# A change to a kernel

A Trainium2 kernel in raw Bass. Each change is traced through the code before it is run; then its result is given, and at the end why.

## The inputs

From the reference program:

~~~python
D_MODEL = 1024
BATCH = 1
SEQ = 128
DEPTH = 2
DEC_BATCH = 1
DEC_SEQ = 256
PAST_LEN = 128
GRID_W = 64
ROPE_BASE = 10000.0
EPS = 1e-6
Q_BLOCK = 128
MLA_HEADS = 8
MLA_NOPE = 64
MLA_ROPE = 32
MLA_V = 64
MLA_Q_RANK = 384
MLA_KV_RANK = 256
GQA_HEADS = 8
GQA_KV_HEADS = 2
GQA_DIM = 64
DIFF_HEADS = 4
DIFF_DIM = 64
DIFF_V = 2 * DIFF_DIM
N_EXPERTS = 16
EXPERT_FF = 1024
CAPACITY_FACTOR = 2
N_BRANCH = 3
IN_SIZES = (MLA_Q_RANK, MLA_KV_RANK, MLA_ROPE,
            GQA_HEADS * GQA_DIM, GQA_KV_HEADS * GQA_DIM, GQA_KV_HEADS * GQA_DIM,
            DIFF_HEADS * 2 * DIFF_DIM, DIFF_HEADS * 2 * DIFF_DIM, DIFF_HEADS * DIFF_V,
            D_MODEL, D_MODEL, D_MODEL)
IN_COLS = sum(IN_SIZES)
kernel_name = 'hybrid_diffusion_mla_gqa_diffattn_ec_step'
~~~

The reference program's inputs, by name, type and shape:

~~~text
x_prompt: float32 [1, 128, 1024]
x_sample: float32 [1, 256, 1024]
cache_mla_ckv: float32 [1, 2, 128, 256]
cache_mla_kpe: float32 [1, 2, 128, 32]
cache_gqa_k: float32 [1, 2, 128, 2, 64]
cache_gqa_v: float32 [1, 2, 128, 2, 64]
cache_diff_k: float32 [1, 2, 128, 4, 128]
cache_diff_v: float32 [1, 2, 128, 4, 128]
c: float32 [1, 1024]
c_ctx: float32 [1024]
w_ada: float32 [2, 1024, 6144]
b_ada: float32 [2, 6144]
norm1: float32 [2, 1024]
norm2: float32 [2, 1024]
w_in: float32 [2, 1024, 6048]
mla_q_norm: float32 [2, 384]
mla_kv_norm: float32 [2, 256]
mla_w_uq: float32 [2, 384, 768]
mla_w_uk: float32 [2, 256, 8, 64]
mla_w_uv: float32 [2, 256, 8, 64]
gqa_q_norm: float32 [2, 64]
gqa_k_norm: float32 [2, 64]
diff_lam_q1: float32 [2, 64]
diff_lam_k1: float32 [2, 64]
diff_lam_q2: float32 [2, 64]
diff_lam_k2: float32 [2, 64]
diff_subln: float32 [2, 128]
w_br_mla: float32 [2, 512, 1024]
w_br_gqa: float32 [2, 512, 1024]
w_br_diff: float32 [2, 512, 1024]
w_out: float32 [2, 1024, 1024]
w_router: float32 [2, 1024, 16]
w_gate: float32 [2, 16, 1024, 1024]
w_up: float32 [2, 16, 1024, 1024]
w_down: float32 [2, 16, 1024, 1024]
final_norm: float32 [1024]
~~~

## The kernel

This version passes the check below. Parts that the changes do not touch are left out, as marked.

~~~python
from contextlib import ExitStack
import math
import numpy as np
import concourse.bass as bass
from concourse import mybir
F32 = mybir.dt.float32
ALU = mybir.AluOpType
ACT = mybir.ActivationFunctionType
AX = mybir.AxisListType.X
P = 128
D = 1024
KC = D // P
DEPTH = 2
NT = 3
# ... lines 15 to 19 left out
NE, FF = 16, 1024
# ... lines 21 to 24 left out
SLOTS = 8
# ... lines 26 to 31 left out
ALL_EXP = NE * EXP_UNITS
GE = 4
NG = NE // GE
# ... lines 35 to 37 left out
G_K, G_V = 512, 640
D_K, D_V = 512, 1024
C_ID = 0
C_ONE = C_ID + P
C_COS = C_ONE + P
C_IOTA = C_COS + 2 * 192
C_LAM = C_IOTA + CAP_S
C_W = C_LAM + 2 * DEPTH
def lam_init(layer):
    return 0.8 - 0.6 * math.exp(-0.3 * layer)
def constants():
    c = np.zeros((P, C_W), np.float32)
    c[:, C_ID:C_ID + P] = np.eye(P)
    c[:, C_ONE:C_ONE + P] = 1.0
    token = np.arange(2 * P)
    axes = ((token // 64).astype(np.float32), (token % 64).astype(np.float32))
    at = C_COS
    tables = []
    for width in (64, 32):
        half = width // 4
        freqs = (np.float32(10000.0) ** (-np.arange(half, dtype=np.float32) / np.float32(half))).astype(np.float32)
        cos, sin = [], []
        for pos in axes:
            ang = (pos[:, None] * freqs[None, :]).astype(np.float32)
            co, si = np.cos(ang), np.sin(ang)
            cos += [co, co]
            sin += [-si, si]
        tables += [np.concatenate(cos, 1), np.concatenate(sin, 1)]
    table = np.concatenate(tables, 1).astype(np.float32)
    for t in range(2):
        c[:, at + 192 * t:at + 192 * (t + 1)] = table[t * P:(t + 1) * P]
    c[:, C_IOTA:C_IOTA + CAP_S] = np.arange(1, CAP_S + 1)
    for layer in range(DEPTH):
        c[:, C_LAM + 2 * layer] = lam_init(layer)
        c[:, C_LAM + 2 * layer + 1] = 1.0 - lam_init(layer)
    return c
class Signal:
    def __init__(self, handle, per, base):
        self.s, self.per, self.base = handle, per, base
    def at(self, layer, n):
        return layer * self.per + (n + self.base)
    def in_group(self, layer, g, n):
# ... lines 80 to 134 left out
LATE = (1, 2, 0)
USERS += [("out", t, h) for t in LATE for h in range(2)]
# ... lines 137 to 147 left out
def user_banks():
    fill_of = {u: (i, len(FILL[i]) - k) for i in range(NJ) for k, u in enumerate(FILL[i])}
    bank, before, latest, holder = [], [], {6: -2, 7: -1}, {}
    for n, user in enumerate(USERS):
# ... lines 152 to 156 left out
        bank.append(b)
        before.append(holder.get(b))
        latest[b], holder[b] = n, n
    return bank, before
# ... lines 161 to 166 left out
    on = [USER_AT[u] for u in FILL[i] if BANK[USER_AT[u]] == b]
# ... lines 168 to 180 left out
def placed(extra):
# ... lines 182 to 190 left out
    for layer in range(DEPTH):
        two = sorted(range(0, RING, 2), key=lambda i: min(last.get(i, i - SLOTS), last.get(i + 1, i - SLOTS)))
# ... lines 193 to 195 left out
        turn = [n % SLOTS for n in range(whole)] + [4]
        turn += [(5, 0, 1, 2, 4, 3)[n % RING] for n in range(len(body) - len(turn))]
        for unit, n in zip(body, turn):
            put(layer, [unit], [ring[n]])
        at = [place[layer, u][0] for u in body[-RING:]]
# ... lines 201 to 205 left out
        turn = sooner + later + last_open if layer + 1 == DEPTH else sooner + last_open + later
        for slot in (sooner + later if layer + 1 < DEPTH else turn) + turn:
# ... lines 208 to 211 left out
        turn = sorted(pairs + [[11], [12], [16]], key=lambda group: max(turn.index(slot) for slot in group))
        n = 0
        while experts:
            slots = turn[n % len(turn)]
# ... lines 216 to 229 left out
def packed_attention(w):
    out = np.zeros((DEPTH, ATT_UNITS, P, SLOT), np.float32)
# ... lines 232 to 236 left out
    for n, unit in enumerate(PLAN):
        kind, u = unit[0], unit[1]
        two = slice(2 * u, 2 * u + 2)
        if kind == "ada":
            part = w_ada[:, unit[2], :, u]
        elif kind in ("scale2", "gain2"):
            c = 1024 * (kind == "gain2")
            part = w_ada[:, two, :, 2, c:c + 1024].transpose(0, 2, 1, 3)
        elif kind == "c0":
            part = w_in[:, :, two, 0:ZA_W]
        elif kind == "c1":
            part = w_in[:, :, two, ZA_W:ZA_W + ZG_W]
        elif kind == "c2":
            c = ZA_W + ZG_W + 768 * (u // 4)
            part = w_in[:, :, 2 * (u % 4):2 * (u % 4) + 2, c:c + 768]
        elif kind == "uq":
            part = w_uq[:, :, two]
        elif kind.startswith("gate"):
            c = ATT + D * int(kind[4]) + 256 * u
            part = w_in[:, :, :, c:c + 256]
        elif kind.startswith("br"):
# ... lines 258 to 263 left out
def packed_experts(w):
    parts = [w[n].reshape(DEPTH, NE, 4, 2, P, D).transpose(0, 1, 2, 4, 3, 5) for n in ("w_gate", "w_up", "w_down")]
    units = np.stack(parts, 2).reshape(DEPTH, ALL_EXP, P, SLOT)
    out = np.zeros((DEPTH, ALL_EXP, P * SLOT), np.float32)
# ... lines 268 to 274 left out
def packed_vectors(w):
    out = np.zeros((DEPTH, P, VEC_W), np.float32)
# ... lines 277 to 279 left out
    at = 0
    for name in ("mla_q_norm", "mla_kv_norm", "gqa_q_norm", "gqa_k_norm", "diff_lam_q1", "diff_lam_q2", "diff_lam_k1",
                 "diff_lam_k2"):
        at = put(at, w[name][:, None, :])
    at = put(at, w["w_router"].reshape(DEPTH, KC, P, NE).transpose(0, 2, 1, 3).reshape(DEPTH, P, KC * NE))
    put(at, w["diff_subln"][:, :, None])
    at = VECS["cached"]
    for name in ("mla_ckv", "mla_kpe", "gqa_k", "gqa_v", "diff_k", "diff_v"):
        at = put(at, w["cache_" + name][0].reshape(DEPTH, P, -1))
    for name in ("mla_w_uk", "mla_w_uv"):
        at = put(at, w[name].reshape(DEPTH, 2, P, 512).transpose(0, 2, 1, 3).reshape(DEPTH, P, 1024))
# ... lines 291 to 298 left out
def backbone(nc, a):
    ctx = ExitStack()
    with ctx:
        arena = ctx.enter_context(nc.sbuf_tensor("arena", [P, 36800], F32))
        ring = ctx.enter_context(nc.sbuf_tensor("ring", [P, SLOTS, SLOT], F32))
        PS = ctx.enter_context(nc.psum_tensor("banks", [P, 8, BF], F32))
        def at(start, *shape):
            n = int(np.prod(shape))
            v = arena[:, start:start + n]
            names = "abcd"[:len(shape)]
            if len(shape) == 1:
                return v
            return v.rearrange(f"p ({' '.join(names)}) -> p {' '.join(names)}",
                               **{x: s for x, s in zip(names, shape)})
# ... lines 313 to 332 left out
        XN2 = at(9696, NT, D)
# ... lines 334 to 352 left out
        AFT = at(8576, TOK)[0:NE]
        G2 = at(33536, BF)
        WK = at(26080, TOK)[0:NE]
        SN = at(26464, TOK)[0:NE]
        XG = [at(12768, KC * GE * CAP + XW - CAP), at(26080, KC * GE * CAP + XW - CAP)]
        AFF = at(30720, NT, NE)
        POS = at(30768, NT, NE)
        LG = at(30816, NT, NE)
# ... lines 361 to 366 stand in the diff
        GNK = at(31104, KVR)
        GGQ = at(31360, 64)
        GGK = at(31424, 64)
        GNS, VEC, CTX, UKVS = at(30720, 768), at(34688 + C_W, 385), at(26080, 1568), at(15840, SLOT)
# ... lines 371 to 376 left out
        CST = at(34688, C_W)
        o = 34688 + C_W
        LAMV = at(o, 4, 64)
        WR = at(o + 256, KC, NE)
# ... lines 381 to 384 left out
        RS = at(o + 568, 3)
# ... lines 386 to 395 left out
        WA = at(o, 2, KC, NE)
        WB = at(o + 668, 2, NE)
        WB2 = at(o + 700, NE)[0:2]
        LAM = at(o + 798, 1)
        LIC = at(o + 799, 2)
        WARM = at(o + 720, 5)
        KPR = at(o + 801, 2, ROPE)
        SC = at(o + 866, KC, 32)
        NR = at(o + 1122, P)
        COLS = at(o + 1250, DEPTH, 64)
        assert o + 1250 + DEPTH * 64 <= 36800
        IDT = CST[:, C_ID:C_ID + P]
        ONES = CST[:, C_ONE:C_ONE + P]
        IOTA = CST[:, C_IOTA:C_IOTA + CAP_S]
        idle = ring[:, RING:SLOTS].rearrange("p s n -> p (s n)")
        T1, T2, T3, T4 = (idle[:, 4 * HALF * n:4 * HALF * (n + 1)].rearrange("p (k n) -> p k n", k=4) for n in range(4))
        SUMS = [(idle[:, 3072:3584], idle[:, 3584:4096], at(33024, 4 * P)),
                tuple(at(11232 + 4 * P * n, 4 * P) for n in range(3)), tuple(at(6144 + 4 * P * n, 4 * P) for n in range(3))]
        SUMS = [tuple(x.rearrange("p (k n) -> p k n", k=4) for x in s) for s in SUMS]
# ... lines 415 to 423 left out
        def sem(name, per=0, base=0):
            return Signal(ctx.enter_context(nc.semaphore(name)), per, base)
# ... lines 426 to 447 left out
        mod_t = sem("mod_t", 1)
        aa_ok, first_ok = sem("aa_ok", 1), sem("first_ok", 1)
        gain_mm, gain_row = sem("gain_mm", 1), sem("gain_row", 1)
# ... lines 451 to 456 stand in the diff
        sq2_ok, ms2_ok, root2_ok, za_ok = sem("sq2_ok", 1), sem("ms2_ok", 1), sem("root2_ok", 1), sem("za_ok", 1)
        kpe_ok, qrope_ok = sem("kpe_ok", 1), sem("qrope_ok", 1)
        tr_mm, tr_act, tr_dve = sem("tr_mm", 3), sem("tr_act", 1), sem("tr_dve", 2)
# ... lines 460 to 472 left out
        x1_half, x1_ok, silu_ok = sem("x1_half", NT), sem("x1_ok", NT), sem("silu_ok", NE)
# ... lines 474 to 481 left out
        gu_mm = sem("gu_mm", 2 * NE)
        sig_ok, ac_ok, at_mm, at_ok = sem("sig_ok", NE), sem("ac_ok", NE, 1), sem("at_mm", NE, 1), sem("at_ok", NE)
        y_mm, y_ok = sem("y_mm", NE), sem("y_ok", NE, 1)
# ... lines 485 to 499 left out
        def _(sp):
            sp.dma_start(CST, a["constants"]).then_inc(const_in.s, 16)
# ... lines 502 to 512 left out
            for of, units, group, taken in order:
# ... lines 514 to 517 left out
                if unit == ("ada", 0, 2) and l == 0 and of == 0:
# ... lines 519 to 522 left out
                    sp.dma_start(X[:, 0], a["x_prompt"].rearrange("b p d -> (b p) d")).then_inc(x_in.s, 16)
                    sp.dma_start(X[:, 1:3], a["x_sample"].rearrange("b (t p) d -> p (b t) d", p=P)).then_inc(x_in.s, 16)
# ... lines 525 to 559 left out
        def _(pool):
# ... lines 561 to 565 left out
            def rotate(l, z, heads, width, t):
                c0 = C_COS + 192 * t + (0 if width == 64 else 128)
                half = width // 4
                cos = CST[:, c0:c0 + width].rearrange("p (o n) -> p o n", o=1).to_broadcast([P, heads, width])
                sin = CST[:, c0 + width:c0 + 2 * width].rearrange("p (x h n) -> p x h n", x=2, h=2)
# ... lines 571 to 589 left out
            def column_sums(l, f, q):
                if f:
                    pool.wait_ge(user_mm.s, user_mm.at(l, USER_AT["two", 0, q, M4] + 1))
                elif q:
# ... lines 594 to 614 left out
            def weight_sums(l, b, u):
# ... lines 616 to 619 left out
                elif gate_count(b, u) == 1:
                    pool.wait_ge(mod_t.s, mod_t.at(l, 1))
                elif (b, u) == (0, 2):
                    pool.wait_ge(tr_mm.s, tr_mm.at(l, 3))
                    pool.wait_ge(stored_a.s, stored_a.at(l, 32))
                elif (b, u) == (1, 1):
# ... lines 626 to 638 left out
            for l in range(DEPTH):
# ... lines 640 to 726 left out
                pool.wait_ge(gain_row.s, gain_row.at(l, 1))
# ... lines 728 to 739 left out
            pool.tensor_tensor(XN2[:, 0], X[:, 0], FNG, ALU.mult).then_inc(gain_ok.s, 1)
        @block.scalar
        def _(act):
            def norm_root(l, t):
                if l:
                    act.wait_ge(comb_ok.s, comb_ok.at(l, 2 * t - 4))
                nc.scalar.activation(XN[:, t], X[:, t], ACT.Square, accum_out=ST[:, t:t + 1]).then_inc(ss_ok.s, 1)
                act.wait_ge(ms_ok.s, ms_ok.at(l, t + 1))
                nc.scalar.activation(RS[:, t:t + 1], RS[:, t:t + 1], ACT.Sqrt).then_inc(root_ok.s, 1)
            def rows_out_first(l):
                act.wait_ge(ada_mm.s, ada_mm.at(l, 1))
                nc.scalar.copy(ROW0, PS[:, 6] if l == 0 else PS[:, 4]).then_inc(mod_row.s, 1)
            def ht_first_half(l, t):
                act.wait_ge(ht_mm.s, ht_mm.at(l, t + 1))
                for c in range(4):
                    nc.scalar.activation(hT[:, c, P * t:P * t + P], PS[:, 2 * t, P * c:P * c + P], ACT.Identity,
# ... lines 756 to 762 stand in the diff
                act.wait_ge(user_mm.s, user_mm.at(l, n + 1))
                write(PS[:, BANK[n]]).then_inc(user_act.s, 1)
            def exps(l, j):
                kind, _ = JOBS[j]
                for m in range(1 if kind == "mla" else 2):
# ... lines 768 to 773 left out
                    for r, (lo, hi, bank, c) in enumerate(((0, 384, 0, 0), (384, 512, 0, 384), (512, 896, 1, 0))):
                        ins = nc.scalar.activation(PB[:, b, lo:hi], PS[:, 2 * m + bank, c:c + hi - lo], ACT.Exp,
# ... lines 776 to 778 left out
            def prep(l, j):
                kind, i = JOBS[j]
                act.wait_ge(prep_mm.s, prep_mm.at(l, j + 1))
                if kind == "mla":
                    ins = nc.scalar.copy(QM[0:QD, j % 2], PS[0:QD, 5, 0:TOK])
                else:
                    ins = nc.scalar.copy(QP[:, j % 2], PS[:, 5, 0:TOK])
                ins.then_inc(prep_act.s, 1)
            def values(l, j):
# ... lines 788 to 793 left out
                if kind == "mla":
                    ins = nc.scalar.copy(OT0[:, i // 2], ps[:, 0:TOK])
                elif kind == "gqa":
                    if i == 0:
                        act.wait_ge(stored_a.s, stored_a.at(l, 32))
                    ins = nc.scalar.copy(OT1[:, i], ps[:, 0:TOK])
                else:
                    if i == 0:
                        act.wait_ge(stored_g.s, stored_g.at(l, 32))
                    ins = nc.scalar.copy(OT2[:, i], ps[:, 0:TOK])
# ... lines 804 to 807 left out
            def fill(l, key):
                kind = key[0]
                if kind == "c1":
                    user(l, key, lambda ps: nc.scalar.copy(ZG[:, key[1], 384 * key[2]:384 * key[2] + 384],
                                                           ps[:, 0:384]))
                elif kind == "c2":
                    c = 768 * (key[1] // 6) + 384 * (key[1] % 2)
                    user(l, key, lambda ps: nc.scalar.copy(ZD[:, 0, c:c + 384], ps[:, 0:384]))
                elif kind == "gate0":
                    user(l, key, lambda ps: nc.scalar.activation(MG[:, key[1]], ps[:, 0:TOK], ACT.Tanh, scale=0.5))
                elif kind in ("gate", "two"):
                    b, u, m = key[1:]
                    if m in (M5, M1):
# ... lines 821 to 824 left out
                        user(l, key, lambda ps: nc.scalar.copy(PM5 if m == M5 else PM1, ps[:, 0:HALF]))
# ... lines 826 to 832 left out
            for l in range(DEPTH):
# ... lines 834 to 843 left out
                for t in range(NT):
                    for h in range(2):
                        if (t, h) == (0, 1):
                            ht_first_half(l, 2)
                        user(l, ("c0", t, h), lambda ps: nc.scalar.copy(ZA[:, t, 336 * h:336 * h + 336],
# ... lines 849 to 859 left out
                nc.scalar.copy(CQT, PS[:, 0:3, 0:TOK]).then_inc(tr_act.s, 1)
                for t in range(NT):
                    for h in range(2):
                        user(l, ("q", t, h), lambda ps: nc.scalar.copy(QQ[:, t, 384 * h:384 * h + 384],
# ... lines 864 to 867 left out
                for i in range(NJ + 1):
# ... lines 869 to 884 left out
                    if i < NJ:
                        for m in range(2 if JOBS[i][0] == "gqa" else 1):
# ... lines 887 to 890 left out
                            nc.scalar.copy(PT[:, n % 2, 0:384], PS[:, turn_banks(n)[0], 0:384]).then_inc(pt_act.s, 1)
                for key in LAST_GATES:
                    fill(l, key)
                    if key[1:] == (2, 1, M1):
                        act.wait_ge(recd_ok.s, recd_ok.at(l, 1))
# ... lines 896 to 907 stand in the diff
                        of = LG[:, STREAMS[n - 1][0]:STREAMS[n - 1][-1] + 1]
                        nc.scalar.activation(of, of, ACT.Exp).then_inc(aexp_ok.s, 1)
                    if n == 1:
                        nc.scalar.activation(WARM[:, 0:1], AA[:, 1, 0, 0:1], ACT.Sqrt, scale=0.0)
# ... lines 912 to 927 left out
                def gates_out(g):
                    act.wait_ge(dgt_mm.s, dgt_mm.in_group(l, g, 1))
                    nc.scalar.copy(DGT[g % 2], PS[:, 6, 0:TOK]).then_inc(dgt_ok.s, 1)
                gather_out(0)
                for g in range(NG):
                    for e in range(GE):
# ... lines 934 to 943 left out
                        nc.scalar.copy(AT, PS[:, 4].rearrange("p (q n) -> p q n", q=4)).then_inc(at_ok.s, 1)
# ... lines 945 to 949 left out
            nc.scalar.activation(XN[:, 0], XN2[:, 0], ACT.Copy, scale=RS[:, 0:1]).then_inc(prompt_ok.s, 1)
            norm_root(DEPTH, 2)
        @block.vector
        def _(dve):
# ... lines 954 to 958 left out
            def norm_mean(l, t):
                dve.wait_ge(ss_ok.s, ss_ok.at(l, t + 1))
                nc.vector.tensor_scalar(RS[:, t:t + 1], ST[:, t:t + 1], 1.0 / D, EPS, ALU.mult, ALU.add)\
                    .then_inc(ms_ok.s, 1)
            def norm_rows(l, t):
                dve.wait_ge(root_ok.s, root_ok.at(l, t + 1))
                nc.vector.reciprocal(RS[:, t:t + 1], RS[:, t:t + 1]).then_inc(rec_ok.s, 1)
# ... lines 966 to 968 left out
                if l < DEPTH:
                    ins = nc.vector.tensor_scalar(XN[:, t], X[:, t], RS[:, t:t + 1], None, ALU.mult)
                else:
                    ins = nc.vector.scalar_tensor_tensor(out=XN[:, t], in0=X[:, t], scalar=RS[:, t:t + 1], in1=FNG,
# ... lines 973 to 980 left out
            def h2_out(l, n):
                dve.wait_ge(h2_mm.s, h2_mm.at(l, n + 1))
                nc.vector.tensor_copy(H2[:, 4:8].rearrange("p c n -> p (c n)"), PS[:, 2 * min(n, 1) + 1]).then_inc(h2_dve.s, 1)
            def modulation(l, key):
# ... lines 985 to 990 left out
                if key == ("adat", 2):
# ... lines 992 to 994 left out
                    for s in range(2):
                        nc.vector.tensor_tensor(WA[:, s], WR, AA[:, 1, s].rearrange("p (k o) -> p k o", o=1)
                                                .to_broadcast([P, KC, NE]), ALU.mult)
# ... lines 998 to 1023 left out
            def maxima(l, j):
                kind, _ = JOBS[j]
                for m in range(1 if kind == "mla" else 2):
# ... lines 1027 to 1031 left out
                    for r, (w, bank, c) in enumerate(((384, 0, 0), (128, 0, 384), (384, 1, 0))):
                        ins = nc.vector.reduce_max(MX[:, b, r:r + 1], PS[:, 2 * m + bank, c:c + w], AX)
                    link(ins, l)
                    nc.vector.tensor_scalar(NB[:, b], MX[:, b], -SCALE[kind], None, ALU.mult).then_inc(max_ok.s, 1)
            def prep(l, j):
# ... lines 1037 to 1043 left out
                elif kind == "diff":
# ... lines 1045 to 1089 left out
            def product(l, key):
# ... lines 1091 to 1105 left out
                elif m == M6:
                    link(nc.vector.tensor_tensor(PU2, ps, PM1, ALU.add), l)
                    ins = nc.vector.tensor_tensor(PM1, PU2, PM5, ALU.add)
                elif m == M3:
                    dve.wait_ge(user_dve.s, user_dve.at(l, evacuated(USER_AT[key[0], b, u, M6])))
                    ins = nc.vector.tensor_tensor(first[:, HALF:TOK], ps, PM1, ALU.add)
                elif m == M7:
# ... lines 1113 to 1151 left out
            for l in range(DEPTH):
# ... lines 1153 to 1167 left out
                for t in range(NT):
                    for col, w, gain, r in ((0, QR, GNQ, t), (Z_KV, KVR, GNK, 3 + t)):
                        z = ZA[:, t, col:col + w]
                        ins = nc.vector.scalar_tensor_tensor(out=z, in0=z, scalar=R2[:, r:r + 1], in1=gain,
# ... lines 1172 to 1175 left out
                nc.vector.tensor_copy(LIC, CST[:, C_LAM + 2 * l:C_LAM + 2 * l + 2])
# ... lines 1177 to 1190 left out
                for i in range(NJ + 1):
# ... lines 1192 to 1207 left out
                    for key in FILL[i]:
# ... lines 1209 to 1212 left out
                        elif key[0] == "square":
                            mean_square(l, key[1])
                        elif key[0] in ("br0", "br1"):
                            branch(l, key)
                        elif key[0] in ("ada", "adat"):
# ... lines 1218 to 1240 left out
                nc.vector.tensor_copy(WB2, PS[0:2, 4, 0:NE]).then_inc(shift_ok.s, 1)
                for c in range(KC):
                    branch(l, ("br2", c))
                    if c == 0:
                        dve.wait_ge(shift_mm.s, shift_mm.at(l, 2))
                        nc.vector.tensor_copy(WB, PS[:, 4, 32:32 + 2 * NE].rearrange("p (s e) -> p s e", s=2))\
                            .then_inc(shift_ok.s, 1)
                def gain_rows():
                    dve.wait_ge(gain_mm.s, gain_mm.at(l, 1))
                    nc.vector.tensor_tensor(ROW0[:, 0:256], PS[:, 5 if ahead else 4, 0:256], BR[:, BF:BF + 256], ALU.add)\
                        .then_inc(gain_row.s, 1)
# ... lines 1252 to 1256 left out
                def residual(i):
                    t = LATE[i]
                    for h in range(2):
                        n = USER_AT["out", t, h]
                        dve.wait_ge(user_mm.s, user_mm.at(l, n + 1))
                        x = X[:, t, BF * h:BF * h + BF]
# ... lines 1263 to 1268 left out
                        if (i, h) == (1, 0):
                            h2_out(l, 0)
                    if i == 2:
                        positions_out(0)
                        dispatch_part(0, 1, 2).then_inc(early_ok.s, 1)
                        h2_out(l, 2)
                    dve.wait_ge(ss_t.s, ss_t.at(l, i + 1))
                    r = RS[:, t:t + 1]
                    nc.vector.tensor_scalar(r, ST[:, t:t + 1], 1.0 / D, EPS, ALU.mult, ALU.add)\
# ... lines 1278 to 1284 stand in the diff
                    ps = PS[:, 0, 0:nt * NE].rearrange("p (t e) -> p t e", t=nt)
                    lg, st, rs = LG[:, t0:t0 + nt], ST[:, t0:t0 + nt], RS[:, t0:t0 + nt]
                    for n in range(nt):
                        ins = nc.vector.scalar_tensor_tensor(out=lg[:, n], in0=ps[:, n], scalar=rs[:, n:n + 1],
                                                             in1=WB[:, 1 - i], op0=ALU.mult, op1=ALU.add)
                    link(ins, l)
# ... lines 1291 to 1296 stand in the diff
                    nc.vector.tensor_tensor(AFF[:, t0:t0 + nt], lg,
                                            rs.rearrange("p (t o) -> p t o", o=1).to_broadcast([P, nt, NE]),
                                            ALU.mult).then_inc(aff_ok.s, 1)
                def positions(i):
# ... lines 1301 to 1303 left out
                    link(nc.vector.tensor_copy(wk, (PS[0:NE, 2, 0:256], PS[0:NE, 0, 256:384])[i]), l)
# ... lines 1305 to 1312 left out
                def positions_out(i):
                    t0, nt = STREAMS[i][0], len(STREAMS[i])
                    dve.wait_ge(pos_t.s, pos_t.at(l, i + 1))
                    link(nc.vector.tensor_copy(POS[:, t0:t0 + nt], PS[:, 0, 64:64 + nt * NE]
# ... lines 1317 to 1324 left out
                h2_out(l, 1)
# ... lines 1326 to 1363 left out
                for g in range(NG):
# ... lines 1365 to 1387 left out
                    def add(n):
                        t, h = n // 2, n % 2
                        x = X[:, t, BF * h:BF * h + BF]
# ... lines 1391 to 1414 left out
        def _(pe):
# ... lines 1416 to 1420 left out
            def settle(ins):
                if owed:
                    ins.then_inc(used[owed.pop()].s, 1)
                return ins
# ... lines 1425 to 1431 left out
            def turn(out, src, rows=P):
                return pe.transpose(out, src, IDT[0:rows, 0:rows])
            def norm_turn(l, t):
                pe.wait_ge(xn_ok.s, xn_ok.at(l, t + 1))
                for c in range(KC):
                    ins = turn(PS[:, 2 * t + c // 4, P * (c % 4):P * (c % 4) + P], XN[:, t, P * c:P * c + P])
                    if c == 0:
                        settle(ins)
                ins.then_inc(ht_mm.s, 1)
            def h2_turn(l, n):
                pe.wait_ge(x1_half.s, x1_half.at(l, n + 1))
# ... lines 1443 to 1460 stand in the diff
            def affinity_turn(l, i):
                pe.wait_ge(aff_ok.s, aff_ok.at(l, i + 1))
                for n, t in enumerate(STREAMS[i]):
                    ps = (PS[0:NE, 2, P * n:P * n + P], PS[0:NE, 0, 256:384])[i]
                    ins = turn(ps, AFF[:, t])
                ins.then_inc(aff_t.s, 1)
            def position_turn(l, i):
                pe.wait_ge(pos_ok.s, pos_ok.at(l, i + 1))
                apart(pe)
                for n, t in enumerate(STREAMS[i]):
                    ins = turn(PS[:, 0, 64 + NE * n:64 + NE * n + NE], SN[:, P * t:P * t + P], NE)
                ins.then_inc(pos_t.s, 1)
            def ada_block(l, i, k, ps):
                n = arrived(l, "ada", i, k)
                for j in range(4):
                    ins = pe.matmul(ps[32 * j:32 * j + 32], SC[:, k], slots[n][:, BF * j:BF * j + BF],
                                    start=k == 0, stop=k == KC - 1)
                    if j == 0:
                        settle(ins)
# ... lines 1480 to 1491 left out
            def half_ada(l, kind, ps, k):
                n = arrived(l, kind, k // 2)
                for j in range(4):
# ... lines 1495 to 1497 left out
                    if j == 0:
                        settle(ins)
                if k % 2 and k < KC - 1:
                    ins.then_inc(used[n].s, 1)
                elif k % 2:
                    owed.append(n)
                return ins
            def mod_turn(rows, ps):
                for q in range(rows.shape[1] // P):
                    ins = settle(turn(ps[:, P * q:P * q + P], rows[:, P * q:P * q + P]))
                return ins
            def project(l, key, units, stride, width, col, t, last):
                ps = user_bank(l, key)
                for k in range(KC):
# ... lines 1512 to 1518 left out
                    c0 = (k % 2) * stride + col
                    ins = pe.matmul(ps[:, 0:width], hT[:, k, P * t:P * t + P], slots[n][:, c0:c0 + width],
                                    start=k == 0, stop=k == KC - 1)
                    if k == 0:
                        settle(ins)
# ... lines 1524 to 1528 left out
            def gate(l, b, c):
# ... lines 1530 to 1532 left out
                for k in range(KC):
                    ins = pe.matmul(ps[:, 0:TOK], w[:, k, P * (c % 2):P * (c % 2) + P], hT[:, k], start=k == 0,
                                    stop=k == KC - 1)
                    if k == 0:
                        settle(ins)
# ... lines 1538 to 1540 left out
            def product(l, key):
# ... lines 1542 to 1552 left out
                for k in range(4):
                    ins = pe.matmul(ps[:, 0:HALF], lhs[:, k], rhs[:, k], start=k == 0, stop=k == 3)
                    if k == 0:
                        settle(ins)
# ... lines 1557 to 1559 left out
            def two(l, key):
# ... lines 1561 to 1574 left out
                for k in range(4):
                    ins = pe.matmul(ps[:, 0:HALF], lhs[:, k], rhs[k], start=k == 0, stop=k == 3)
                    if k == 0:
                        settle(ins)
# ... lines 1579 to 1587 left out
            def branch(l, b, c):
# ... lines 1589 to 1597 left out
                for k in range(4):
                    ins = pe.matmul(ps[:, 0:TOK], w[:, k, P * (c % 4):P * (c % 4) + P], o[:, k], start=k == 0,
                                    stop=k == 3)
                    if k == 0:
                        settle(ins)
# ... lines 1603 to 1605 left out
            def borrow(l, i, key):
                b = BANK[USER_AT[key]]
                if b < 6 and BEFORE[USER_AT[key]] is None:
# ... lines 1609 to 1611 left out
                    elif b == 4:
# ... lines 1613 to 1615 left out
            def fill(l, key):
# ... lines 1617 to 1620 left out
                elif kind == "c2":
                    half, q = key[1] // 6, key[1] % 2
                    project(l, key, [("c2", 4 * half + u) for u in range(4)], 768, 384, 384 * q, 0, False)
                elif kind == "two":
                    two(l, key)
                elif kind == "gate":
                    product(l, key)
                elif kind == "square":
                    square(l, key)
                elif kind == "gate0":
                    gate(l, 0, key[1])
                elif kind == "ada":
# ... lines 1633 to 1639 left out
                elif kind == "adat":
# ... lines 1641 to 1645 left out
            def prep(l, j):
# ... lines 1647 to 1653 left out
                if kind == "mla":
                    if i % 2 == 0:
                        for c in range(2):
                            settle(pe.matmul(PS[:, 4], UKV[:, 0, c, NOPE * i:NOPE * (i + 2)], CKT[:, c],
# ... lines 1658 to 1660 left out
                    for t in range(NT):
                        ins = turn(PS[0:QD, 5, P * t:P * t + P], QQ[:, t, QD * i:QD * i + QD])
                elif kind == "gqa":
                    if i == 0:
                        pe.wait_ge(gq_ok.s, gq_ok.at(l, 1))
                        for kt, src in enumerate((ZG[:, 0, G_K:G_K + 128], CTX_GK, ZG[:, 1, G_K:G_K + 128],
                                                  ZG[:, 2, G_K:G_K + 128])):
                            settle(turn(PS[:, 4, P * kt:P * kt + P], src))
                    for t in range(NT):
                        ins = turn(PS[:, 5, P * t:P * t + P], ZG[:, t, P * i:P * i + P])
                        if t == 0:
                            settle(ins)
                else:
# ... lines 1674 to 1676 left out
                    for kt, src in enumerate((ZD[:, 0, k0:k0 + P], CTX_DK[:, P * i:P * i + P], ZD[:, 1, k0:k0 + P],
                                              ZD[:, 2, k0:k0 + P])):
                        settle(turn(PS[:, 4, P * kt:P * kt + P], src))
                    for t in range(NT):
                        ins = turn(PS[:, 5, P * t:P * t + P], ZD[:, t, P * i:P * i + P])
                ins.then_inc(prep_mm.s, 1)
            def scores(l, j):
# ... lines 1684 to 1693 left out
                if kind == "mla":
                    q, k = QM[0:QD, b], KT[0:QD, b]
                    settle(pe.matmul(PS[:, 0, 0:384], q[:, P:2 * P], k[:, P:NKEY], start=True, stop=True))
# ... lines 1697 to 1701 left out
                for bank, c0, t0, k0, k1 in ((0, 0, P, P, NKEY), (0, 384, 0, 0, P), (1, 0, 2 * P, P, NKEY)):
                    for m in range(2):
                        r = slice(64 * m, 64 * m + 64)
                        ins = settle(pe.matmul(PS[:, 2 * m + bank, c0:c0 + k1 - k0], q[r, t0:t0 + P], k[r, k0:k1],
                                               start=True, stop=True))
                        if bank == 1:
                            ins.then_inc(score_mm.s, 1)
            def turn_probs(l, j):
                for m in range(2 if JOBS[j][0] == "gqa" else 1):
# ... lines 1711 to 1721 left out
                    elif first == 4:
# ... lines 1723 to 1725 left out
                    settle(turn(PS[:, first, 0:P], p[:, 384:512]))
                    for q, at_q in enumerate((0, 512)):
                        turn(PS[:, first, P * (q + 1):P * (q + 2)], p[:, at_q:at_q + P])
                    for kt in range(1, 3):
                        for q, at_q in enumerate((0, 512)):
                            ins = turn(PS[:, second, 256 * (kt - 1) + P * q:256 * (kt - 1) + P * q + P],
                                       p[:, at_q + P * kt:at_q + P * kt + P])
                    ins.then_inc(pt_mm.s, 1)
            def values(l, j):
# ... lines 1735 to 1742 left out
                for r, (job, m) in enumerate(values_of(j)):
# ... lines 1744 to 1746 left out
                    elif kind == "gqa":
# ... lines 1748 to 1755 left out
                for out, v, pt in heads:
                    settle(pe.matmul(out[:, 0:P], v[0], pt[:, 0:P], start=True, stop=True))
# ... lines 1758 to 1766 left out
            turn(PS[:, 6, 0:16], CR, 16).then_inc(cond_t.s, 1)
            pe.wait_ge(cond_ok.s, 1)
            for l in range(DEPTH):
                if l == 0:
                    ada(0, 0, PS[:, 6]).then_inc(ada_mm.s, 1)
                    pe.wait_ge(vec_in.s, DEPTH * 48)
                    turn(PS[:, 7, 0:P], NR).then_inc(vec_t.s, 1)
# ... lines 1774 to 1787 left out
                for c in range(3):
                    for t in range(NT):
                        ins = turn(PS[:, c, P * t:P * t + P], ZA[:, t, P * c:P * c + P])
                        if (c, t) == (0, 0):
                            settle(ins)
                ins.then_inc(tr_mm.s, 1)
                pe.wait_ge(late_in.s, late_in.at(l, len(VECS) * 16))
                for c in range(2):
                    k0 = Z_KV + P * c
                    for kt, src in enumerate((ZA[:, 0, k0:k0 + P], CTX_CKV[:, P * c:P * c + P], ZA[:, 1, k0:k0 + P],
                                              ZA[:, 2, k0:k0 + P])):
                        ins = turn(PS[:, 3 + c, P * kt:P * kt + P], src)
                ins.then_inc(tr_mm.s, 1)
                pe.wait_ge(kpe_ok.s, kpe_ok.at(l, 1))
                for kt, src in enumerate((ZA[:, 0, Z_PE:Z_PE + ROPE], CTX_KPE, KPR[:, 0], KPR[:, 1])):
                    ins = turn(PS[0:ROPE, 5, P * kt:P * kt + P], src)
# ... lines 1804 to 1818 left out
                for kt in range(4):
                    ps = user_bank(l, ("v", kt))
                    for c in range(2):
                        ins = pe.matmul(ps, CKT[:, c, P * kt:P * kt + P], UKV[:, 1, c], start=c == 0, stop=c == 1)
                        if c == 0:
                            settle(ins)
# ... lines 1825 to 1840 left out
                for key in LAST_GATES:
                    fill(l, key)
                    if key[1:] == (2, 1, M4):
                        pe.wait_ge(aa_ok.s, aa_ok.at(l, 1))
                        for k in range(KC):
                            ins = pe.matmul(PS[0:2, 4, 0:NE], MODC[:, :, 24 + k], WR[:, k], start=k == 0, stop=k == KC - 1)
                            if k == 0:
                                settle(ins)
                        ins.then_inc(shift_mm.s, 1)
                pe.wait_ge(shift_ok.s, shift_ok.at(l, 1))
                for s in range(2):
                    ins = settle(pe.matmul(PS[:, 4, 32 + NE * s:32 + NE * s + NE], IDT[0:2, s:s + 1].to_broadcast([2, P]),
# ... lines 1853 to 1857 left out
                def next_ada(first, last):
                    if l + 1 < DEPTH:
                        for k in range(first, last):
                            ins = ada_block(l + 1, 0, k, PS[:, 4])
                        if last == KC:
                            ins.then_inc(ada_mm.s, 1)
                def gain(first, last):
                    for k in range(first, last):
                        ins = half_ada(l, "gain2", PS[:, 5 if l + 1 < DEPTH else 4], k)
                    if last == KC:
                        ins.then_inc(gain_mm.s, 1)
                if l + 1 < DEPTH:
                    gain(0, KC)
                    pe.wait_ge(shift_ok.s, shift_ok.at(l, 2))
                    next_ada(0, 4)
                pe.wait_ge(user_dve.s, user_dve.at(l, evacuated(USER_AT["br2", KC - 1])))
                def out(ps, t, h, k):
# ... lines 1875 to 1878 left out
                    return settle(ins) if k == 0 else ins
                for t in LATE[:2]:
                    for h in range(2):
                        if (t, h) == (2, 1):
                            h2_turn(l, 0)
                        ps = user_bank(l, ("out", t, h))
# ... lines 1885 to 1915 stand in the diff
                            pe.wait_ge(comb_ok.s, comb_ok.in_group(l, g - 1, 0))
                            pe.wait_ge(dgt_ok.s, dgt_ok.in_group(l, g - 1, 1))
                            pe.wait_ge(disp_ok.s, disp_ok.in_group(l, g, 1))
                        else:
                            pe.wait_ge(early_ok.s, early_ok.at(l, 1))
                            pe.wait_ge(xn_t.s, xn_t.at(l, 2))
                    else:
# ... lines 1923 to 1925 left out
                        elif c >= 6:
                            pe.wait_ge(freed.s, freed.in_group(l, 0, 1))
                    for t in range(1, 3):
                        settle(pe.matmul(gather_bank(g, c)[:, 0:P], XN2[:, t, P * c:P * c + P],
                                         DD[:, t].rearrange("p e s -> p (e s)"), start=t == 1, stop=t == 2))
                def gather_prompt(g, c):
                    pe.matmul(gather_bank(g, c)[:, P:P + GE * CAP_P], XN2[:, 0, P * c:P * c + P], DD[:, 0, :, 0:CAP_P],
                              start=True, stop=True).then_inc(gather_mm.s, 1)
                def gates_turn(g):
                    pe.wait_ge(gated_ok.s, gated_ok.in_group(l, g, 1))
                    pe.wait_ge(gather_act.s, gather_act.in_group(l, g, 4))
                    for t in range(NT):
                        ins = settle(turn(PS[:, 6, P * t:P * t + P], DD[:, t].rearrange("p e s -> p (e s)")))
                    ins.then_inc(dgt_mm.s, 1)
                def wide(g, e, first, u, lhs, bank, done):
                    i = arrived(l, "expert", (g * GE + e) * EXP_UNITS + first + u)
                    for k in range(2 * u, 2 * u + 2):
                        for h in range(2):
                            c0 = (k % 2) * D + BF * h
                            ins = pe.matmul(PS[64 * h:64 * h + 64, bank], lhs(k), slots[i][:, c0:c0 + BF],
                                            start=k == 0, stop=k == KC - 1)
                            if (k, h) == (0, 0):
                                settle(ins)
# ... lines 1949 to 1951 left out
                        ins.then_inc(done.s, 1)
                        owed.append(i)
                for c in range(2):
                    gather_sample(0, c)
# ... lines 1956 to 1966 stand in the diff
                    gather_prompt(0, c)
                if l + 1 < DEPTH:
                    pe.wait_ge(mod_row.s, mod_row.at(l + 1, 1))
                    gather_sample(0, 5)
# ... lines 1971 to 1975 left out
                for g in range(NG):
                    for e in range(GE):
# ... lines 1978 to 1999 left out
                        for q in range(4):
                            ins = turn(PS[:, 4, P * q:P * q + P], AC[:, P * q:P * q + P])
                            if q == 0:
                                settle(ins)
# ... lines 2004 to 2015 left out
                    for n in range(6):
# ... lines 2017 to 2021 left out
                        for c, c1 in ((0, 256), (256, BF)) if n == 0 else ((0, BF),):
                            ins = pe.matmul(combine_bank(g, n)[:, c:c1], w, YS[0 if t else 1][:, BF * h + c:BF * h + c1],
                                            start=True, stop=True)
                            if c1 == 256:
                                settle(ins)
# ... lines 2027 to 2037 left out
def kernel(**inputs):
# ... lines 2039 to 2042 left out
    for name in _INS:
        x = np.ascontiguousarray(inputs[name])
        arrays[f"in_{name}"] = x
        args[name] = nc.dram_tensor(f"in_{name}", x.shape, mybir.dt.from_np(x.dtype), kind="ExternalInput").ap()
    for name, pack, of in (("w_att", packed_attention, _ATT), ("w_exp", packed_experts, _EXP), ("w_vec", packed_vectors, _VEC)):
        x = pack({n: np.asarray(inputs[n]) for n in of})
# ... lines 2049 to 2051 left out
    args["constants"] = nc.dram_tensor("in_constants", (P, C_W), F32, kind="ExternalInput").ap()
# ... lines 2053 to 2058 left out
~~~

## The check

Each version is built for the chip and then run in the instruction-level simulator with its race detector on. The run must end, and the outputs must be finite and agree with the reference within bounds. A version can fail by a data race, a semaphore race, a deadlock, NaN or inf, wrong values, a read of memory that it has not written, or a refusal by the build. The simulator fills memory that was never written with NaN and refuses most reads of bytes that still belong to an earlier tile.

## Change 1, to the kernel above

~~~diff
--- before.py
+++ after.py
@@ -361,6 +361,7 @@
         M8 = at(30864, 8)[0:NE]
         EXTRA = [17888, 19936, 21984, 30976, 6144, 15840, 3072, 1024, 24032]
         H2 = at(0, KC, P)
+        PARTS = at(9504, P)
         FNG = at(11744, D)
         X = at(27648, NT, D)
         GNQ = at(30720, QR)
@@ -451,6 +452,7 @@
         ss_ok, root_ok, ms_ok, xn_ok = sem("ss_ok", NT), sem("root_ok", NT), sem("ms_ok", NT), sem("xn_ok", NT)
         ss_t, root_t, ms_t, xn_t = sem("ss_t", NT), sem("root_t", NT), sem("ms_t", NT), sem("xn_t", NT)
         h2_mm, h2_act, h2_dve = sem("h2_mm", NT), sem("h2_act", NT), sem("h2_dve", NT)
+        h2_half, parts_mm, parts_ok = sem("h2_half", NT), sem("parts_mm", NT), sem("parts_ok", NT)
         ht_mm, ht_act, ht_dve = sem("ht_mm", NT), sem("ht_act", 4 * NT), sem("ht_dve", 4 * NT)
         user_mm = sem("user_mm", len(USERS))
         user_act, user_dve = sem("user_act", N_ACT_USERS), sem("user_dve", N_DVE_USERS)
@@ -756,7 +758,7 @@
                                          scale=AA[:, 0, min(t, 1), c:c + 1], bias=MODC[:, min(t, 1), c:c + 1])\
                         .then_inc(ht_act.s, 1)
             def h2_out(l, n):
-                act.wait_ge(h2_mm.s, h2_mm.at(l, n + 1))
+                act.wait_ge(h2_half.s, h2_half.at(l, n + 1))
                 nc.scalar.copy(H2[:, 0:4].rearrange("p c n -> p (c n)"), PS[:, 2 * min(n, 1)]).then_inc(h2_act.s, 1)
             def user(l, key, write):
                 n = USER_AT[key]
@@ -896,12 +898,17 @@
                         nc.scalar.activation(SQD, SQD, ACT.Sqrt).then_inc(rootd_ok.s, 1)
                 act.wait_ge(aa_ok.s, aa_ok.at(l, 1))
                 for n, t in enumerate(LATE):
+                    if n == 2:
+                        h2_out(l, n)
                     act.wait_ge(x1_ok.s, x1_ok.at(l, n + 1))
                     nc.scalar.activation(XN2[:, t], X[:, t], ACT.Square, accum_out=ST[:, t:t + 1])\
                         .then_inc(ss_t.s, 1)
-                    h2_out(l, n)
+                    if n < 2:
+                        h2_out(l, n)
                     act.wait_ge(ms_t.s, ms_t.at(l, n + 1))
                     nc.scalar.activation(RS[:, t:t + 1], RS[:, t:t + 1], ACT.Sqrt).then_inc(root_t.s, 1)
+                    act.wait_ge(parts_mm.s, parts_mm.at(l, n + 1))
+                    nc.scalar.copy(PARTS, PS[:, 5, 0:P]).then_inc(parts_ok.s, 1)
                     if n >= 1:
                         nc.scalar.activation(WARM[:, n:n + 1], AA[:, 1, 0, 0:1], ACT.Exp, scale=0.0)
                         act.wait_ge(logit_ok.s, logit_ok.at(l, n))
@@ -1278,7 +1285,8 @@
                         .then_inc(ms_t.s, 1)
                     dve.wait_ge(root_t.s, root_t.at(l, i + 1))
                     link(nc.vector.reciprocal(r, r), l)
-                    nc.vector.tensor_scalar(XN2[:, t], X[:, t], r, None, ALU.mult).then_inc(xn_t.s, 1)
+                    if i < 2:
+                        nc.vector.tensor_scalar(XN2[:, t], X[:, t], r, None, ALU.mult).then_inc(xn_t.s, 1)
                 def affinities(i):
                     t0, nt = STREAMS[i][0], len(STREAMS[i])
                     dve.wait_ge(router_mm.s, router_mm.at(l, i + 1))
@@ -1291,6 +1299,8 @@
                     link(nc.vector.reduce_max(st, lg, AX), l)
                     top = st.rearrange("p (t o) -> p t o", o=1).to_broadcast([P, nt, NE])
                     nc.vector.tensor_tensor(lg, lg, top, ALU.subtract).then_inc(logit_ok.s, 1)
+                    if i:
+                        nc.vector.tensor_scalar(XN2[:, 0], X[:, 0], RS[:, 0:1], None, ALU.mult).then_inc(xn_t.s, 1)
                     dve.wait_ge(aexp_ok.s, aexp_ok.at(l, i + 1))
                     link(nc.vector.reduce_sum(st, lg, AX), l)
                     link(nc.vector.reciprocal(rs, st), l)
@@ -1443,18 +1453,34 @@
                 for c in range(KC):
                     if c == 4:
                         pe.wait_ge(x1_ok.s, x1_ok.at(l, n + 1))
-                    ins = settle(turn(PS[:, 2 * min(n, 1) + c // 4, P * (c % 4):P * (c % 4) + P],
-                                      X[:, LATE[n], P * c:P * c + P]))
+                    ins = turn(PS[:, 2 * min(n, 1) + c // 4, P * (c % 4):P * (c % 4) + P], X[:, LATE[n], P * c:P * c + P])
+                    if c == 3:
+                        ins.then_inc(h2_half.s, 1)
+                    elif c < KC - 1:
+                        settle(ins)
                 ins.then_inc(h2_mm.s, 1)
+            def router_parts(l, n):
+                if n:
+                    pe.wait_ge(parts_ok.s, parts_ok.at(l, n))
+                elif l + 1 < DEPTH:
+                    pe.wait_ge(gain_row.s, gain_row.at(l, 1))
+                pe.wait_ge(h2_act.s, h2_act.at(l, n + 1))
+                s = min(LATE[n], 1)
+                for k in range(KC):
+                    if k == 4:
+                        pe.wait_ge(h2_dve.s, h2_dve.at(l, n + 1))
+                    j = 32 * (k % 4)
+                    ins = pe.matmul(PS[j:j + NE, 5, 0:P], WA[:, s, k], H2[:, k], start=k < 4, stop=k >= 4)
+                    if k == 0:
+                        settle(ins)
+                ins.then_inc(parts_mm.s, 1)
             def router(l, n):
-                pe.wait_ge(h2_act.s, h2_act.at(l, n + 1))
-                pe.wait_ge(h2_dve.s, h2_dve.at(l, n + 1))
-                t = LATE[n]
-                bank, col = 0, NE * max(t - 1, 0)
-                for k in range(KC):
-                    ins = pe.matmul(PS[:, bank, col:col + NE], H2[:, k], WA[:, min(t, 1), k],
-                                    start=k == 0, stop=k == KC - 1)
-                    if k == 0:
+                pe.wait_ge(parts_ok.s, parts_ok.at(l, n + 1))
+                col = NE * max(LATE[n] - 1, 0)
+                for j in range(0, P, 32):
+                    ins = pe.matmul(PS[:, 0, col:col + NE], PARTS[j:j + NE], IDT[j:j + NE, j:j + NE], start=j == 0,
+                                    stop=j == 96)
+                    if j == 0:
                         settle(ins)
                 if n:
                     ins.then_inc(router_mm.s, 1)
@@ -1885,31 +1911,40 @@
                         for k in range(KC):
                             ins = out(ps, t, h, k)
                         ins.then_inc(user_mm.s, 1)
-                router(l, 0)
+                router_parts(l, 0)
                 pair = [user_bank(l, ("out", 0, h)) for h in range(2)]
                 for k in range(KC):
                     for h in range(2):
                         ins = out(pair[h], 0, h, k)
                         if k == KC - 1:
                             ins.then_inc(user_mm.s, 1)
+                        if (k, h) == (3, 0):
+                            router(l, 1)
                     if k % 2 and k < KC - 1:
                         ins.then_inc(used[place[l, ("wout", k // 2)][0]].s, 1)
+                    if k == 0:
+                        router(l, 0)
                     if k == 1:
                         h2_turn(l, 1)
                     if k == 2:
-                        router(l, 1)
-                    if k == 3:
+                        router_parts(l, 1)
+                    if k == 5:
                         affinity_turn(l, 0)
                 owed.append(place[l, ("wout", 3)][0])
                 position_turn(l, 0)
                 if l + 1 == DEPTH:
-                    gain(0, 5)
+                    gain(0, 4)
+                else:
+                    next_ada(4, 5)
                 h2_turn(l, 2)
-                if l + 1 < DEPTH:
-                    next_ada(4, 5)
+                router_parts(l, 2)
+                if l + 1 == DEPTH:
+                    gain(4, 6)
                 else:
-                    gain(5, KC)
+                    next_ada(5, 6)
                 router(l, 2)
+                if l + 1 == DEPTH:
+                    gain(6, KC)
                 def gather_sample(g, c):
                     if c < 2:
                         if g:
@@ -1956,11 +1991,12 @@
                 affinity_turn(l, 1)
                 for c in range(2, 5):
                     gather_sample(0, c)
-                next_ada(5, KC)
+                next_ada(6, 7)
                 if l + 1 == DEPTH:
                     pe.wait_ge(gain_row.s, gain_row.at(l, 1))
                     gather_sample(0, 5)
                 position_turn(l, 1)
+                next_ada(7, KC)
                 pe.wait_ge(disp_ok.s, disp_ok.in_group(l, 0, 1))
                 pe.wait_ge(xn_t.s, xn_t.at(l, 3))
                 for c in range(5):
~~~

### Trace

1. Hunks in order.
 - `PARTS = at(9504, P)`: arena columns 9504 to 9631.
 - `h2_half`, `parts_mm`, `parts_ok`: three semaphores, NT each.
 - ACT `h2_out` waits `h2_half` instead of `h2_mm`.
 - ACT LATE loop: the third `h2_out` comes before its Square; a copy of `PS[:, 5, 0:P]` into PARTS is added per trip.
 - DVE: the third `XN2` scaling moves from `residual` into `affinities(1)`.
 - PE `h2_turn`: increments at c == 3 and c == 7, settles elsewhere.
 - PE `router_parts`: bank 5, four 16-partition outputs at 0, 32, 64, 96.
 - PE `router`: four matmuls with K = 16 from PARTS into bank 0.
 - PE order of `router_parts`, `router`, `affinity_turn`, `gain` and `next_ada` changes.

2. PARTS space. Known neighbours are AFT, 8576 to 8959, and `XN2`, from 9696; 9504 to 9631 meets neither. Other names in lines 313 to 352 are left out, so an older tenant cannot be ruled out from print.

3. Can ACT read half of the `h2_turn` output too early? Turns c = 0..3 fill bank 0 (n = 0) or bank 2 (n = 1, 2), and c == 3 carries `h2_half`. The Trainium skill's TensorE page states that MATMULs complete in program order, so c = 0..2 have landed. ACT reads only that bank; c = 4..7 write the next bank. DVE still waits `h2_mm`. No bank is shared by the two engines at that moment.

4. Is H2 overwritten too soon? For n = 1, ACT writes `H2[:, 0:4]` after `h2_half` reaches 2. `h2_turn(l, 1)` follows `router_parts(l, 0)` on PE, and ACT itself waited `parts_mm` 1. DVE waits `h2_mm` 2, later still on PE. Trip n = 2 has the same shape, so the old operands are consumed first.

5. `router_parts` accumulation. k = 0..3 have start=True and write partitions 0-15, 32-47, 64-79, 96-111 of bank 5; k = 4..7 add to those. The zero region is bank times quadrant, so the four starts do not clear each other. These are column tiles, which may share a bank; `ada_block` has that form as well. ACT then copies all 128 partitions, including rows 16-31 of each quadrant. Those rows held earlier bank 5 data (`prep` turned into `PS[:, 5, ...]` over all 128 partitions for gqa and diff), and `router` uses only `PARTS[j:j+NE]`. Nothing never-written enters the result.

6. Bank 5 ownership. In layer 0 gain used bank 5; `router_parts` waits `gain_row` for n = 0. In layer 1 gain uses bank 4, and `h2_act` 1 puts earlier ACT reads behind, with the `br2` wait covering DVE. For n = 1 and 2, `parts_ok` n guards the copy. This closes.

7. Third XN2 write. DVE needs ACT's Square scratch write finished: `ss_t` 3 was waited in `residual(2)`. `RS[:, 0:1]` is still the reciprocal root, because `reciprocal(rs, st)` comes later on DVE. `gather_prompt` waits `xn_t` 3, while sample gathers wait `xn_t` 2. Ordered.

8. Deadlock question. ACT trip 0: x1_ok 1, h2_half 1, ms_t 1, parts_mm 1. PE issues `router_parts(l, 0)` before it needs `parts_ok` 1. Trip 1: h2_half 2 comes at k == 1, parts_mm 2 at k == 2, router(l, 1) at k == 3, then logit_ok 1. Trip 2: h2_half 3 needs x1_half 3 only; ms_t 3 follows the Square and `ss_t` 3; `router(l, 2)` waits parts_ok 3, reachable. In the last layer `gain_mm` now follows `router(l, 2)`, needing DVE's `ms_t` 3; the position of the `gain_rows` call is left out, but no printed line places it before `residual(2)`. `next_ada(7, KC)` follows `position_turn(l, 1)`; `ada_mm` then serves `mod_row`. No printed cycle.

9. `router` columns. n = 0 uses column 0, n = 1 column 16, n = 2 column 0. `router(l, 1)` with start clears bits but not column 0's data. Column 0 is rewritten by n = 2 only after parts_ok 3, which follows ms_t 3 and so DVE's `affinities(0)` reads. Arithmetic: `lhsT = PARTS[j:j+16]` (16 by 128), `rhs = IDT[j:j+16, j:j+16]` (identity), giving tokens by experts; four terms sum to the logits. Values are right if the writes are serial.

10. Are those four writes serial? `for j in range(0, P, 32): ins = pe.matmul(PS[:, 0, col:col + NE], PARTS[j:j + NE], IDT[j:j + NE, j:j + NE], ...)`. At j = 0 the operands sit in partitions 0-15, row tile 0; at j = 32 in 32-47, row tile 32; then 64 and 96. K = 16, so each occupies one 32-row strip. Every output is all 128 partitions of bank 0, columns col..col+15. The next matmul sits in another row group, so the array may run them together: the skill's TensorE page gives start offsets near 4 ns for such tiles, and pc-ordered completion does not stop overlap. The PSUM page states that different row tiles cannot access the same PSUM bank at once, that software must synchronise them, and that this case collides. Is there a line between them? Between j = 0 and j = 32 there is no wait; `settle` only attaches an increment.

11. Does other code keep such writes apart? The gqa/diff scores alternate rows 0-63 and 64-127, but with output `PS[:, 2 * m + bank, ...]`: m = 0 and m = 1 go to separate banks. `position_turn` turns 16-row `SN` into bank 0 and first calls `apart(pe)`, whose body is left out. The new loop has no wait between its matmuls, and the conflict recurs in `router(l, 0)`, `router(l, 1)` and `router(l, 2)`, in both layers.

12. Weighing. Handoffs, accumulation bits and order close on printed lines. The fault met first is in `router(l, 0)` of layer 0: four matmuls from four row tiles into bank 0, all quadrants, with no wait between them. That would show as a PSUM bank conflict. The doubts are whether the simulator's checker models row-tile concurrency, and the hidden tenants near column 9504. The forecast is a race on bank 0.

Verdict before the run: it fails with a data race (chance of passing: 30 in 100).

### Result

The version failed with a data race.

~~~text
PsumBankConflict: PSUM bank conflict (core 0): PE WRITE(banks) and the earlier PE WRITE(banks) both use PSUM bank 0, partitions 0-31, and nothing orders them: the earlier instruction is PE instruction #1320 and engine PE is only synchronized with PE instructions through #1317. PSUM collision: two Tensor Engine matmuls from different row tiles (stationary operands at SBUF partitions 0 and 32, tiling mode 32x128) write the same PSUM bank quadrant (partitions 0-127 and 0-127) without ordering. The PE array runs different row tiles of one tiling mode concurrently; on trn2 this is NRT error 1004 (PSUM_COLLISION) at 4 or more fp32 columns per matmul and silently wrong sums at 1-2 columns.
Prior Instruction I-7690 :  PE Matmult wait:S[parts_ok]>=1 out=[dt.float32@banks_set:[[4096, 128], [1, 16]]] in=[dt.float32@arena_set+34688:[[36800, 16], [1, 16]], dt.float32@arena_set+9504:[[36800, 16], [1, 128]]] start_tensor_calc=True stop_tensor_calc=False tile_size=(32, 128) tile_position=(0, 0) 
Current Instruction I-7691 :  PE Matmult out=[dt.float32@banks_set:[[4096, 128], [1, 16]]] in=[dt.float32@arena_set+1212320:[[36800, 16], [1, 16]], dt.float32@arena_set+1187104:[[36800, 16], [1, 128]]] start_tensor_calc=False stop_tensor_calc=False tile_size=(32, 128) tile_position=(32, 0) 
~~~

## Trying a fix

Steps 10 and 11 found this fault: the stationary `PARTS[j:j + NE]` at j = 0 (I-7690) and j = 32 (I-7691) gives row tiles 0 and 32, both writing bank 0 unordered. One shared row tile is needed; full-height operands with `IDT[:, j:j + NE]` select the same rows without new waits.

~~~diff
--- before.py
+++ after.py
@@ -1479,5 +1479,5 @@
                 col = NE * max(LATE[n] - 1, 0)
                 for j in range(0, P, 32):
-                    ins = pe.matmul(PS[:, 0, col:col + NE], PARTS[j:j + NE], IDT[j:j + NE, j:j + NE], start=j == 0,
+                    ins = pe.matmul(PS[:, 0, col:col + NE], PARTS, IDT[:, j:j + NE], start=j == 0,
                                     stop=j == 96)
                     if j == 0:
~~~

All four matmuls now use 128 rows from partition 0, so they share one row tile and queue order suffices. Each identity slice still picks 16 rows, so the sums are unchanged. The new risk is the unused rows of PARTS: a NaN there times zero would spread, but `prep` left finite data on all partitions of bank 5. Hidden tenants near column 9504 and left-out waits remain, so a pass is likely but not certain. Chance of passing: 78 in 100.

The patched version passed the check.

The run confirms the cure in the simulator; on a chip the patched version was not run. All four matmuls remain, now sharing one row tile, and no wait is added. Given up are the 16-row contraction and any overlap between row tiles. "One shared row tile is needed" is too strong: waits that order the four matmuls would also meet the rule. Unused rows of PARTS now enter times zero and must be finite. "`prep` left finite data" is incomplete: in layer 0 `gain` writes bank 5 later, over rows fixed on left-out lines.

## Why change 1 failed

The rule is in the message and on the Trainium skill's PSUM page: different row tiles of one tiling mode may not write one PSUM bank and quadrant at the same time, and software must order them. Completion in program order does not keep overlapping writes apart.

The unchanged kernel contracted full-height `H2[:, k]` against `WA`, so no two row tiles arose there.

A chip would be harmed: both sources give error 1004, and 16 columns are written.

The trace in hindsight. The forecast before the run was right. Step 10 decided it; the result settles step 12's doubt whether the checker models row tiles. One step is false. Step 8 says "h2_half 3 needs x1_half 3 only"; `h2_turn(l, 2)` stands on PE behind `affinity_turn(l, 0)`, which waits `aff_ok` 1, and `position_turn(l, 0)`, which waits `pos_ok` 1. Step 2 rests on hidden arena tenants, step 6 partly on hidden bank users, and step 11 leaves `apart` open. Step 11's recurrence in later calls and layer 1 was not reached by the failing run, though the code makes it likely. The patched version ran clean in the simulator with `PARTS` at the same place.

To carry over. When TensorE instructions use different row tiles of one tiling mode, as when a contraction is split into slices of one size at different start partitions, check whether their outputs share a PSUM bank and quadrant, in the same columns or not: such writes need explicit ordering between the row tiles, outputs in separate banks or quadrants, or operands that keep them in one row tile.
